# A change to a kernel

A Trainium2 kernel in raw Bass. Each change is traced through the code before it is run; then its result is given, and at the end why.

## The inputs

From the reference program:

~~~python
D_MODEL = 1024
BATCH = 1
SEQ = 512
DEPTH = 2
HEAD_DIM = 64
NSA_HEADS = 8
NSA_KV_HEADS = 2
NSA_GROUP = NSA_HEADS // NSA_KV_HEADS
SB_HEADS = 8
CMP_BLOCK = 32
CMP_STRIDE = 16
SLC_BLOCK = 64
SLC_TOPK = 16
WINDOW = 512
WIN_QBLOCK = 128
SLC_QCHUNK = 64
SB_QBLOCK = 128
D_FF = 2816
CONV_WIDTH = 3
ROPE_THETA = 10000.0
RMS_EPS = 1e-6
NEG_INF = -1e30
FORCE_BONUS = 1e4
NSA_WIDTH = NSA_HEADS * HEAD_DIM
KV_WIDTH = NSA_KV_HEADS * HEAD_DIM
SB_WIDTH = SB_HEADS * HEAD_DIM
IN_SPLITS = (NSA_WIDTH, 6 * KV_WIDTH, 3 * NSA_HEADS, 3 * SB_WIDTH, 2 * D_MODEL)
IN_WIDTH = sum(IN_SPLITS)
DEPTH_2 = 1
NA_HEADS = 8
NA_WIDTH = NA_HEADS * HEAD_DIM
NA_ROWS = 8
NA_COLS = 16
GRID_W = 64
DIL_PAIRS = ((128, 1), (512, 4), (2048, 16))
NB_GROUPS = len(DIL_PAIRS)
NB_HEADS_PER_GROUP = 4
NB_HEADS = NB_GROUPS * NB_HEADS_PER_GROUP
NB_WIDTH = NB_HEADS * HEAD_DIM
ALIBI_MAX_EXP = 8.0
LOCAL_QBLOCK = 64
N_IN = 3 * NA_WIDTH + 3 * NB_WIDTH + 2 * D_MODEL
NORM_EPS = 1e-6
def setup_inputs(seed=0):
    out = dict(first_inputs(seed))
    for name, value in second_inputs(seed + 1).items():
        if name != "x":
            out[name + "_2"] = value
    return out
def setup_inputs(seed=0):
    import zlib
    import numpy as np
    out = dict(_drawn_inputs(seed))
    spreads = {}
    factors = {'ck_pe': 28.492,
     'ck_b1': 48.519,
     'cv_pe': 4.859,
     'cv_b1': 7.888,
     'conv_b': 4.051,
     'g_post_ffn': 3.237,
     'ffn1_pre_g_2': 3.345,
     'ffn1_post_g_2': 4.931,
     'na_rpb_2': 2.773,
     'mix_post_g_2': 2.782,
     'ffn2_pre_g_2': 3.945,
     'ffn2_post_g_2': 5.8}
    for name, (base, spread) in spreads.items():
        noise = np.random.default_rng([zlib.crc32(name.encode()), seed]).standard_normal(out[name].shape)
        drawn = base * np.exp(spread * noise) if base else spread * noise
        out[name] = jnp.asarray(drawn.astype(out[name].dtype))
    for name, factor in factors.items():
        out[name] = (out[name] * factor).astype(out[name].dtype)
    return out
~~~

## The kernel

This version passes the check below. Parts that the changes do not touch are left out, as marked.

~~~python
import concourse.bass as bass
from concourse import mybir
from contextlib import ExitStack
import numpy as np
P = 128
T = 512
D = 1024
KT = D // P
TT = T // P
HD = 64
FF = 2816
FT = FF // P
FH = FT // 2
DEPTH = 2
# ... lines 15 to 17 left out
NEG = -1e30
# ... lines 19 to 23 left out
VL = UL // 2
# ... lines 25 to 41 left out
WIN = 2 * P
NA_KIND, NA_COL, NA_V = (0, 1, 1, 2), (0, 8, 24, 32), ((0, 1), (4, 5), (5, 6), (2, 3))
# ... lines 44 to 50 left out
VG = 2 * P + 24
# ... lines 52 to 60 left out
def shape_constants():
# ... lines 62 to 79 left out
    mask = np.full((P, 3, 32), NEG, np.float32)
# ... lines 81 to 93 left out
def build(nc, A, consts, consts2, toep, out):
# ... lines 95 to 99 left out
    with ctx:
        def sem(name):
            return ctx.enter_context(nc.semaphore(name))
        def keep(name, shape, dt=f32):
            return ctx.enter_context(nc.sbuf_tensor(name, shape, dt))
# ... lines 105 to 107 left out
        ident_bf = keep("ident_bf", [P, P], bf16)
# ... lines 109 to 124 left out
        sq = keep("sq", [P, 2, T])
# ... lines 126 to 133 left out
        class Region:
# ... lines 135 to 138 left out
            def get(self, name, shape, dt=f32):
                return self.stack.enter_context(nc.sbuf_tensor(name, shape, dt))
# ... lines 141 to 212 left out
        with Region() as r:
# ... lines 214 to 235 left out
            with Region() as q:
# ... lines 237 to 244 left out
                obhi = q.get("obhi", [P, 6, T], f32r)
                oblo = q.get("oblo", [P, 6, T], f32r)
                with Region() as n:
                    aqT = n.get("aqT", [P, 4, T])
                    akT = n.get("akT", [P, 4, T])
                oahi = q.get("oahi", [P, 4, T], f32r)
                oalo = q.get("oalo", [P, 4, T], f32r)
                with Region() as n:
                    ob = n.get("ob", [P, 6, T])
                with Region() as n:
# ... lines 255 to 268 left out
                    with Region() as m:
                        avT = m.get("avT", [P, 4, T])
                        aP = m.get("aP", [P, 3, 2, WIN])
                        aPT = m.get("aPT", [P, 2, 2, WIN])
                        namask_bf = m.get("namask_bf", [P, 3, 32], bf16)
                        astat = m.get("astat", [P, 3, 32])
                with Region() as n:
                    y2hi = n.get("y2hi", [P, KT, T], f32r)
                    y2lo = n.get("y2lo", [P, KT, T], f32r)
                    ga2 = n.get("ga2", [P, T])
                    gb2 = n.get("gb2", [P, T])
# ... lines 280 to 282 left out
        pair = [ctx.enter_context(nc.psum_tensor(f"pair{i}", [P, 2, 512], f32)) for i in range(4)]
        bank = [pair[i // 2][:, i % 2, :] for i in range(8)]
        YSUM = bank[6]
# ... lines 286 to 289 left out
        tile_done = sem("tile_done")
        dve_read = sem("dve_read")
        SEMS = {}
        for name in """const_in const_rest const2_in table_in pos_in gp_in gp1_in gq_in zeros_set toep_zero toep_filled
            tables_t tables_copied ang_ready sin_done tables_ready negones_set
            tok_done sq0_done sq1_done half_set root1_done root2_done x_ready xg_ready turned hh_ready h_ready
            rs_ready rope_done k_exchanged cmp_in kvAB_ready v_ready v_ready_dve gate_ready
            cmp_hid cmp_act cmp_out cmp_ready cs_done cs_masked cs_exp cs_probs
            nsa_scores nsa_max nsa_exp nsa_scaled nsa_transposed nsa_copied nsa_pv nsa_ohi nsa_ofree
# ... lines 299 to 305 stand in the diff
            SEMS[name] = sem(name)
        S = type("Named", (), SEMS)
        NSA = [step for t in range(4) for step in [(t, None, None)] + [(t, b, i) for b in range(2) for i in range(TT)]]
        NSA_SCORES = [k for k, step in enumerate(NSA) if step[1] is not None]
        NSA_AT = {k: a for a, k in enumerate(NSA_SCORES)}
        NK, NA_ = len(NSA), len(NSA_SCORES)
        SBN = 4 * TT
# ... lines 313 to 317 left out
        DIL_UNITS = [(DEPTH * VL + u // 2, u % 2) for u in range(34, 43)]
        NA_UNITS = [(DEPTH * VL + u // 2, u % 2) for u in range(43, 49)]
        def held(s0, i):
            return (2 * s0 + i) % 4
        def at_unit(v, s0, j):
            return v + (s0 + j) // 2, (s0 + j) % 2
        def spare(hi, lo):
            return [t.rearrange("p k c -> p (k c)") for t in (hi, lo)]
        X_O, Y_O = spare(onhi[:, :, :], onlo[:, :, :]), spare(oshi[:, :, :], oslo[:, :, :])
        X_D, Y_D = spare(a1hi[:, 0:4], a1hi[:, 4:8]), spare(a1hi[:, 8:12], a1lo[:, 8:12])
        X_2, Y_2 = spare(oahi[:, :, :], oalo[:, :, :]), spare(obhi[:, 0:4], oblo[:, 0:4])
# ... lines 329 to 334 stand in the diff
            return (pair[u0 % 2], pair[1 - u0 % 2]) if q == 0 else (pair[2], pair[3])
        def pair_unit(u0, i, q):
            return DEPTH * VL + i + (u0 + 2 + q) // 2, (u0 + q) % 2
        def block_a(w, s, m, k):
            return by_k(w[:, s, :])[:, 4 * k:4 * k + 4, m * P:(m + 1) * P]
        def dil_cols(k, g, t, tiles):
# ... lines 341 to 343 left out
        w_in, w_in2 = A["w_in"], A["w_in_2"]
        @block.sync
        def _(sp):
            def unit(v, s, parts):
                sp.wait_ge(lo_ready, 2 * v + s + 1)
                for dst, src in parts:
                    sp.dma_start(dst, src).then_inc(w_loaded[s], 16)
            def wide(W, c0, s):
                src = W.rearrange("(k p) c -> p k c", p=P)[:, :, bass.ds(c0, 256)]
                dst = raw[:, s, :].rearrange("p (k c) -> p k c", k=8)
                return [(dst[:, 0:4], src[:, 0:4]), (dst[:, 4:8], src[:, 4:8])]
            def twin(Wa, ca, Wb, cb, s):
                dst = raw[:, s, :].rearrange("p (k t c) -> p k t c", k=8, t=2)
                return [(dst[:, :, i], W.rearrange("(k p) c -> p k c", p=P)[:, :, bass.ds(c, P)])
                        for i, (W, c) in enumerate(((Wa, ca), (Wb, cb)))]
            def valued(W, ks, s):
                k0, k1 = ks
                src = W[k0 * P:k1 * P, :].rearrange("(k p) c -> p k c", p=P)
                dst = raw[:, s, 0:(k1 - k0) * VG].rearrange("p (k c) -> p k c", k=k1 - k0)
                return [(dst[:, :, 0:P], src[:, :, 896:1024]), (dst[:, :, P:VG], src[:, :, 1152:1304])]
            def rows(W, c, ks, s):
# ... lines 365 to 377 left out
            def down(v, s0, W, gp, gq_to=None, gq=None, gp1_to=None):
                n = len(DOWN_PARTS)
                for j in range(2 * n):
                    vv, s = at_unit(v, s0, j)
                    unit(vv, s, rows(W, j // n, DOWN_PARTS[j % n], s))
                    if j == 2:
                        sp.wait_ge(tile_done, 4 * v + 2 * s0)
                        sp.dma_start(gp_d[:, :], row(gp)).then_inc(S.gp_in, 16)
                if gq is not None:
                    sp.wait_ge(tile_done, 4 * v + 2 * s0 + 2 * (n + 2))
                    sp.dma_start(gq_to[:, :], row(gq)).then_inc(S.gq_in, 16)
                    sp.dma_start(gp1_to[:, :], half_row(gp)).then_inc(S.gp1_in, 16)
            def gated(W, c0, Wp, kp, m, s):
                dst = raw[:, s, 0:(KT + kp) * P].rearrange("p (k c) -> p k c", k=KT + kp)
                return [(dst[:, 0:KT], W.rearrange("(k p) c -> p k c", p=P)[:, :, bass.ds(c0, P)]),
                        (dst[:, KT:KT + kp], Wp.rearrange("(k p) c -> p k c", p=P)[:, :, bass.ds(m * P, P)])]
            for i in range(TT):
                sp.dma_start(x[:, i, :], A["x"][0, i * P:(i + 1) * P, :]).then_inc(x_in[i], 16)
# ... lines 396 to 398 left out
            for l in range(DEPTH):
                for kv, name in enumerate(("ck", "cv")):
                    for d in range(2):
                        sp.dma_start(perows[:, 2 * l + kv, d * HD:(d + 1) * HD], A[name + "_pe"][l]).then_inc(S.table_in, 16)
                    sp.dma_start(cb1[kv * HD:(kv + 1) * HD, l:l + 1], A[name + "_b1"][l].rearrange("(p o) -> p o", o=1)).then_inc(S.table_in, 16)
# ... lines 404 to 408 left out
            for l in range(DEPTH):
                v0 = l * VL
                W = w_in[l]
# ... lines 412 to 419 left out
                for kv, name in enumerate(("ck", "cv")):
                    for d in range(2):
                        sp.dma_start(w1[d * HD:(d + 1) * HD, kv], A[name + "_w1"][l].rearrange("(p d) h -> d p h", d=HD)).then_inc(S.cmp_in, 16)
                    sp.dma_start(w2[kv * HD:(kv + 1) * HD, :], A[name + "_w2"][l]).then_inc(S.cmp_in, 16)
# ... lines 424 to 432 left out
                sp.dma_start(gp_o[:, :], row(A["g_post_mix"][l])).then_inc(S.gp_in, 16)
                sp.dma_start(gq_o[:, :], row(A["g_pre_ffn"][l])).then_inc(S.gq_in, 16)
                with sp.Fori(0, FH) as i:
                    for s in range(2):
                        unit(v0 + 16 + i, s, twin(A["w_up"][l], (2 * i + s) * P, A["w_up"][l], (2 * i + s) * P + FF, s))
                down(v0 + 27, 0, A["w_down"][l], A["g_post_ffn"][l], gq_d,
                     A["g_pre_mix"][l + 1] if l + 1 < DEPTH else A["ffn1_pre_g_2"][0], gp1_d)
            v2 = DEPTH * VL
            def na_tables(r):
                for h in range(8):
                    src = bass.AP(tensor=toep.tensor, offset=(15 * h + 7 - r) * TOEP, ap=[[BAND, 16], [TOEP, 8], [1, BAND]])
                    sp.dma_start(tab[16 * r:16 * r + 16, h], src).then_inc(S.tab_in, 16)
            def paired(u0, Wg, Wu):
                for q in range(2):
                    v, s = v2 + (u0 + q) // 2, (u0 + q) % 2
                    unit(v, s, twin(Wg, q * P, Wu, q * P, s))
                with sp.Fori(0, PAIRS) as i:
                    for q, W in enumerate((Wg, Wu)):
                        v, s = pair_unit(u0, i, q)
                        unit(v, s, wide(W, (2 * i + 2) * P, s))
            paired(0, A["ffn1_w_gate_2"][0], A["ffn1_w_up_2"][0])
            down(v2 + 11, 0, A["ffn1_w_down_2"][0], A["ffn1_post_g_2"][0], gq_f, A["mix_pre_g_2"][0], gp1_f)
            W = w_in2[0]
            for u, (v, s) in enumerate(DIL_UNITS):
                unit(v, s, wide(W, 1536 + 768 * (u % 3) + 256 * (u // 3), s))
                if u == 1:
                    sp.wait_ge(tile_done, 2 * (DEPTH * UL + 34))
                    sp.dma_start(cst2[:, :], consts2).then_inc(S.const2_in, 16)
                    sp.wait_ge(S.toep_filled, 16)
                if u >= 1:
                    na_tables(u - 1)
# ... lines 464 to 471 stand in the diff
            sp.dma_start(gq_2[:, :], row(A["ffn2_pre_g_2"][0])).then_inc(S.gq_in, 16)
            paired(69, A["ffn2_w_gate_2"][0], A["ffn2_w_up_2"][0])
            down(v2 + 45, 1, A["ffn2_w_down_2"][0], A["ffn2_post_g_2"][0])
            for i in range(TT):
                sp.wait_ge(S.x_ready, 4 * (2 * DEPTH + 2) + i + 1)
                sp.dma_start(out[0, i * P:(i + 1) * P, :], x[:, i, :]).then_inc(S.out_st, 16)
            sp.wait_ge(S.out_st, 16 * TT)
        @block.gpsimd
        def _(pool):
            pool.memset(warm[:, 0:1], 0.0).then_inc(lo_ready, 2)
            def rest(v, s):
                pool.wait_ge(hi_ready, 2 * v + s + 1)
                pool.tensor_tensor(wlo[:, s, :], raw[:, s, :], whi[:, s, :].bitcast(f32), ALU.subtract).then_inc(lo_ready, 1)
            def rest_in_pieces(u):
                v, s = u // 2, u % 2
                pool.wait_ge(hi_ready, u + 1)
                for c in range(0, 2048, PIECE):
                    o = pool.tensor_tensor(wlo[:, s, c:c + PIECE], raw[:, s, c:c + PIECE], whi[:, s, c:c + PIECE].bitcast(f32), ALU.subtract)
                o.then_inc(lo_ready, 1)
            def valued_rest(u):
                s = u % 2
                pool.wait_ge(hi_ready, u + 1)
                pool.tensor_tensor(wlo[:, s, 0:VN], raw[:, s, 0:VN], whi[:, s, 0:VN].bitcast(f32), ALU.subtract).then_inc(lo_ready, 1)
# ... lines 495 to 516 left out
            def sums_rest(u0, g):
                with pool.Fori(0, PAIRS) as i:
                    for q in range(2):
# ... lines 520 to 526 left out
                        pool.tensor_tensor(block_a(wlo, s, 1, 0), block_a(wlo_sum, s, 1, 0), block_a(whi, s, 1, 0).bitcast(f32),
                                           ALU.subtract).then_inc(lo_ready, 1)
            def spare_rest(u, to):
                hi, lo = to
                pool.wait_ge(hi_ready, u + 1)
                pool.tensor_tensor(lo, raw[:, u % 2, :], hi.bitcast(f32), ALU.subtract).then_inc(lo_ready, 1)
# ... lines 533 to 556 left out
        def _(act):
            def upper(v, s, first=False):
                act.wait_ge(w_loaded[s], 32 * (v + 1))
                if not first:
                    act.wait_ge(tile_done, 4 * v + 2 * s - 2)
                act.activation(whi[:, s, :], raw[:, s, :], ACT.Copy).then_inc(hi_ready, 1)
            def valued_upper(v, s):
                act.wait_ge(w_loaded[s], 32 * (v + 1))
                act.wait_ge(tile_done, 4 * v + 2 * s - 2)
                act.activation(whi[:, s, 0:VN], raw[:, s, 0:VN], ACT.Copy).then_inc(hi_ready, 1)
            def tile(v, s, mt):
                act.wait_ge(tile_done, 4 * v + 2 * s + mt + 1)
# ... lines 569 to 571 left out
            def token_done(v, s, b, c, i):
                if i < TT - 1:
                    act.wait_ge(S.tok_done, 6 * b + 3 * c + i + 1)
                else:
                    act.wait_ge(tile_done, 4 * v + 2 * s + 2)
# ... lines 577 to 601 left out
            def spare_upper(u, done, to):
                act.wait_ge(w_loaded[u % 2], 32 * (u // 2 + 1))
                act.wait_ge(tile_done, 2 * done)
                act.activation(to[0], raw[:, u % 2, :], ACT.Copy).then_inc(hi_ready, 1)
            def next_upper(u, done):
                act.wait_ge(w_loaded[u % 2], 32 * (u // 2 + 1))
                act.wait_ge(tile_done, 2 * done)
# ... lines 609 to 653 left out
            def merge(v, s, yb, gab, yn):
                act.wait_ge(S.y_set, yn + 1)
                for b, (vv, ss) in enumerate(((v, s), (v + s, 1 - s))):
                    tile(vv, ss, 0)
                    act.activation(gab[b][:, :], bank[2 * ss][:, :], ACT.Sigmoid).then_inc(S.gates_set, 1)
                    upper(vv + 1, ss)
                act.wait_ge(S.y_set, yn + 2)
                act.activation(yb, YSUM[:, :], ACT.Copy).then_inc(S.y2_hi, 1)
# ... lines 662 to 828 left out
            v2 = DEPTH * VL
            zero = lambda c: 0
            def paired(u0, g):
# ... lines 832 to 887 left out
                act.wait_ge(tile_done, 2 * (DEPTH * UL + u0 + 2))
# ... lines 889 to 931 left out
            for u in range(9):
# ... lines 933 to 954 left out
                if u == 4:
                    act.wait_ge(S.bqk_dve, 3)
                    act.activation(bv0[0:HD, 4:7], bv0[HD:P, 0:3], ACT.Copy).then_inc(S.bqk_act, 1)
# ... lines 958 to 976 left out
            def alpha_upper(t):
                act.wait_ge(S.alpha_used, t + 1)
                act.activation(obhi[:, t], bank[4 + t % 2][:, :], ACT.Copy).then_inc(S.ob_hi, 1)
            def na_exp(a):
                act.wait_ge(S.na_biased, a + 1)
# ... lines 982 to 984 left out
                o.then_inc(S.na_exp, 1)
            def turned_values(j):
                act.wait_ge(S.av_turned, j + 1)
                act.activation(av[:, j], bank[6][:, :], ACT.Copy).then_inc(S.av_act, 1)
            for u, (v, s) in enumerate(NA_UNITS):
                tile(v, s, 0)
                if u < 2:
                    act.activation(aqT[:, 2 * u].rearrange("p (i r c) -> p r i c", i=TT, r=8),
                                   bank[2 * s][:, :].rearrange("p (r i c) -> p r i c", i=TT, r=8), ACT.Copy, scale=QSCALE).then_inc(S.aqk_act, 1)
                else:
                    to = (avT, akT)[u // 2 - 1][:, 2 * (u % 2)]
                    act.activation(to.rearrange("p (c r) -> p r c", r=8), bank[2 * s][:, :].rearrange("p (r c) -> p r c", r=8), ACT.Copy).then_inc(S.aqk_act, 1)
# ... lines 997 to 1000 left out
                if u == 5:
                    turned_values(4)
                    na_exp(0)
# ... lines 1004 to 1006 left out
                upper(v + 1, s)
# ... lines 1008 to 1019 left out
                    alpha_upper(3)
                if u >= 4:
                    turned_values(4 * u - 14)
            def na_copy(a):
                act.wait_ge(S.na_transposed, a + 1)
                if a >= 2:
                    act.wait_ge(S.na_pv, a - 1)
# ... lines 1027 to 1042 stand in the diff
        @block.vector
        def _(dve):
            def tile(v, s, mt):
                dve.drain()
                dve.wait_ge(tile_done, 4 * v + 2 * s + mt + 1)
            def lower(m, i, s0):
                for h in range(2):
                    dve.wait_ge(S.hh_ready, 8 * m + 2 * i + h + 1)
                    dve.tensor_tensor(hl[:, 4 * h:4 * h + 4, i * P:(i + 1) * P], bank[4 * h + held(s0, i)][:, :].rearrange("p (k c) -> p k c", k=4),
                                      hh[:, 4 * h:4 * h + 4, i * P:(i + 1) * P].bitcast(f32), ALU.subtract).then_inc(S.h_ready, 1)
            def by_tokens(s0, n, b, gp, scale=1.0, xg=None, gq=None, gp1=None, gp1_n=0):
# ... lines 1054 to 1066 left out
                dve.drain().then_inc(dve_read, n)
# ... lines 1068 to 1104 left out
            def merged(v, s, yn, hi, lo, gab, first=None):
                for b, (vv, ss) in enumerate(((v, s), (v + s, 1 - s))):
                    tile(vv, ss, 1)
                    dve.wait_ge(S.gates_set, 2 * yn + b + 1)
                    at = first if first is not None and b == 0 else 2 * ss + 1
                    dve.tensor_tensor(tmp[:, b], bank[at][:, :], gab[b][:, :], ALU.mult).then_inc(dve_read, 1)
                dve.drain()
                dve.tensor_tensor(YSUM[:, :], tmp[:, 0], tmp[:, 1], ALU.add).then_inc(S.y_set, 1)
                dve.wait_ge(S.y2_hi, yn + 1)
                dve.tensor_tensor(lo, YSUM[:, :], hi.bitcast(f32), ALU.subtract).then_inc(S.y_ready, 1)
            dve.memset(eps[:, :], EPS)
            dve.memset(acc[:, :], 0.0).then_inc(S.zeros_set, 1)
            dve.memset(warm[:, 1:2], 0.0).then_inc(dve_read, 2)
            dve.memset(warm[:, 2:3], 0.0).then_inc(S.y_set, 1)
# ... lines 1119 to 1171 left out
            with dve.Fori(0, DEPTH) as l:
# ... lines 1173 to 1175 left out
                def roped(v, s, mt, scale, out, last_read):
# ... lines 1177 to 1180 left out
                    if last_read:
                        o.then_inc(dve_read, 1)
# ... lines 1183 to 1199 left out
                with_pe(kvB[:, 1], bank[1][:, :], 1, 16).then_inc(dve_read, 1)
                for mt in range(2):
                    roped(v0 + 1, 1, mt, 1.0, kT[:, mt], mt == 1)
                dve.drain().then_inc(dve_read, 2)
                dve.drain().then_inc(S.kvAB_ready, 1)
                tile(v0 + 2, 1, 1)
                dve.tensor_copy(nv[:, 2:4, :], pair[3][:, :, 0:2 * P]).then_inc(S.v_ready_dve, 1)
                def sb_qk(c, s):
                    tile(v0 + 3 + c, s, 1)
                    dve.tensor_scalar((sqT, skT)[c][:, 2 * s + 1], bank[2 * s + 1][:, :], QSCALE if c == 0 else 1.0, None, ALU.mult).then_inc(S.sqk_dve, 1)
                    dve.drain().then_inc(dve_read, 1)
                def sb_v(s):
                    tile(v0 + 5, s, 1)
                    dve.tensor_copy(sv[:, 2:4, s * 256:(s + 1) * 256], bank[7][:, :].rearrange("p (i c) -> p i c", i=2)).then_inc(S.sqk_dve, 1)
                    dve.drain().then_inc(dve_read, 1)
# ... lines 1215 to 1339 left out
            v2 = DEPTH * VL
            zero = lambda c: 0
            def paired(u0, g):
# ... lines 1343 to 1367 left out
                def raw_lower(i, q):
# ... lines 1369 to 1371 left out
                    dve.tensor_tensor(block_a(wlo, s, 1, 1), block_a(raw, s, 1, 1), block_a(whi, s, 1, 1).bitcast(f32), ALU.subtract).then_inc(S.raw_lo, 1)
                def whole_product(q):
# ... lines 1374 to 1377 left out
                    dve.drain().then_inc(dve_read, 1)
                def half_product(i, h):
# ... lines 1380 to 1384 left out
                    if h == 1:
                        dve.drain().then_inc(dve_read, 1)
# ... lines 1387 to 1401 left out
                def late(i, q, h):
                    n = N0 + 2 * i + q
                    part = quarters(u0, q)[h][:, 1 - h, 0:256]
                    if h:
                        v, s = pair_unit(u0, i, q)
                        dve.wait_ge(tile_done, 4 * v + 2 * s + 2)
# ... lines 1408 to 1410 left out
                    if h == 1 and q == 0:
                        dve.drain().then_inc(dve_read, 1)
                def product_lower(k):
                    dve.wait_ge(S.a2_hi, FT * g + k + 1)
                    dve.tensor_tensor(a2lo[:, k], a2[:, k], a2hi[:, k].bitcast(f32), ALU.subtract).then_inc(S.act_ready, 1)
# ... lines 1416 to 1432 left out
                dve.tensor_tensor(hsum[:, 1, 2], hsum_f[:, 1, 2], hsum[:, 0, 2].bitcast(f32), ALU.subtract).then_inc(S.hs_ready, 1)
# ... lines 1434 to 1443 left out
                dve.tensor_tensor(hsum[:, 1, 1], hsum_f[:, 1, 1], hsum[:, 0, 1].bitcast(f32), ALU.subtract).then_inc(S.hs_ready, 1)
# ... lines 1445 to 1513 left out
            for u in range(9):
# ... lines 1515 to 1528 left out
                dve.drain().then_inc(dve_read, 1)
                if u == 4:
                    dve.wait_ge(S.bqk_act, 3)
                    dve.tensor_copy(bv0[HD:P, 4:7], bv0[0:HD, 1:4]).then_inc(S.bqk_dve, 1)
            def dil_scale(a):
# ... lines 1534 to 1538 left out
                by = dil_cols(2, g, t, tiles).rearrange("p h (i o) -> p h i o", o=1).broadcast_to([P, 2, len(tiles), WIN // len(tiles)])
# ... lines 1540 to 1546 left out
            dve.tensor_tensor(lse[:, :], lse[:, :], bstat[:, 0, :], ALU.subtract).then_inc(S.lse_ready, 1)
            def alpha_lower(t):
                dve.wait_ge(S.alpha_b, t + 1)
                dve.tensor_tensor(bank[4 + t % 2][:, :], ob[:, t], bank[4 + t % 2][:, :], ALU.mult).then_inc(S.alpha_used, 1)
                dve.wait_ge(S.ob_hi, t + 1)
                dve.tensor_tensor(oblo[:, t], bank[4 + t % 2][:, :], obhi[:, t].bitcast(f32), ALU.subtract).then_inc(S.ob_ready, 1)
            def na_bias(a):
                t, i = a // TT, a % TT
                off = NA_COL[i] - 16 * i + 16
                dve.wait_ge(S.na_scores, a + 1)
# ... lines 1557 to 1563 stand in the diff
                dve.wait_ge(S.av_turned, j + 1)
                dve.tensor_copy(av[:, j], bank[7][:, :]).then_inc(S.av_dve, 1)
            for u, (v, s) in enumerate(NA_UNITS):
                if u == 3:
                    alpha_lower(0)
                    alpha_lower(1)
                if u == 4:
# ... lines 1571 to 1573 left out
                if u == 5:
                    turned_values(5)
                    dve.wait_ge(S.tab_in, 16 * TAB_DMAS)
                    na_bias(0)
                tile(v, s, 1)
                if u < 2:
                    dve.tensor_scalar(aqT[:, 2 * u + 1].rearrange("p (i r c) -> p r i c", i=TT, r=8),
                                      bank[2 * s + 1][:, :].rearrange("p (r i c) -> p r i c", i=TT, r=8), QSCALE, None, ALU.mult).then_inc(S.aqk_dve, 1)
                else:
                    to = (avT, akT)[u // 2 - 1][:, 2 * (u % 2) + 1]
                    dve.tensor_copy(to.rearrange("p (c r) -> p r c", r=8), bank[2 * s + 1][:, :].rearrange("p (r c) -> p r c", r=8)).then_inc(S.aqk_dve, 1)
                dve.drain().then_inc(dve_read, 1)
                if u == 0:
# ... lines 1587 to 1591 left out
                    for g in range(3):
                        o = dve.tensor_tensor(alp[:, g], lseT[:, g], mz[:, 0], ALU.subtract)
# ... lines 1594 to 1609 left out
                if u == 4:
                    dve.wait_ge(S.const2_in, 16)
                    dve.tensor_copy(namask_bf[:, :, :], C2("namask").rearrange("p (a c) -> p a c", a=3)).then_inc(S.namask_set, 1)
                    turned_values(3)
            def na_scale(a):
                dve.wait_ge(S.na_exp, a + 1)
                dve.reciprocal(astat[:, 2, 2 * a:2 * a + 2], astat[:, 1, 2 * a:2 * a + 2])
                dve.drain()
                for hf in range(2):
                    o = dve.tensor_scalar(aP[:, a % 3, hf], aP[:, a % 3, hf], astat[:, 2, 2 * a + hf:2 * a + hf + 1], None, ALU.mult)
# ... lines 1620 to 1637 stand in the diff
        @block.tensor
        def _(pe):
            wh = [whi[:, s, :] for s in range(2)]
            wl = [wlo[:, s, :] for s in range(2)]
            def opened(v, s):
                pe.wait_ge(lo_ready, 2 * v + s + 3)
                pe.wait_ge(dve_read, 2 * v + s + 1)
            def three(out, wt, inp, start, stop, swap=False):
                for a, b, first, last in ((0, 0, True, False), (0, 1, False, False), (1, 0, False, True)):
                    l, r = (inp[a], wt[b]) if swap else (wt[a], inp[b])
                    o = pe.matmul(out, l, r, start=start and first, stop=stop and last)
                return o
            def cols(s, pattern, k, c0, n, **sizes):
                return [w[s].rearrange("p (k c) -> p k c", k=pattern)[:, k, c0:c0 + n] for w in (wh, wl)]
            def dense(v, s, inp, nk, width, tiles, ready=None):
                opened(v, s)
                if ready is not None:
                    for j, (k, ki) in enumerate(tiles[0][1]):
                        ready(ki)
                        for b, _, c0 in tiles:
                            wt = [w[s][:, k * width + c0:k * width + c0 + P] for w in (wh, wl)]
                            o = three(bank[b][:, :], wt, [inp[0][:, ki], inp[1][:, ki]], j == 0, j == nk - 1)
                            if j == nk - 1:
                                o.then_inc(tile_done, 1)
                    return
                for b, ks, c0 in tiles:
                    for j, (k, ki) in enumerate(ks):
                        wt = [w[s][:, k * width + c0:k * width + c0 + P] for w in (wh, wl)]
                        o = three(bank[b][:, :], wt, [inp[0][:, ki], inp[1][:, ki]], j == 0, j == len(ks) - 1)
                    o.then_inc(tile_done, 1)
            H = (hh, hl)
# ... lines 1669 to 1671 left out
            def gated(v, s, src, nk, ready=None):
                opened(v, s)
                for b, at, inp, n in ((2 * s, 0, H, KT), (2 * s + 1, KT, src, nk)):
                    if ready is not None and at:
                        ready()
                    for k in range(n):
                        wt = [w[s][:, (at + k) * P:(at + k + 1) * P] for w in (wh, wl)]
                        o = three(bank[b][:, :], wt, [inp[0][:, k], inp[1][:, k]], k == 0, k == n - 1)
                    o.then_inc(tile_done, 1)
            def tokens_major(v, s, n, c0, outs, order=None):
                for i in range(TT):
                    b, at = outs(i)
                    for k in range(KT):
                        inp = [(t[:, k, i * P:(i + 1) * P] if order is None else order(t, k, i)) for t in H]
                        wt = [w[s][:, k * 256 + c0:k * 256 + c0 + n] for w in (wh, wl)]
                        o = three(bank[b][:, at:at + n], wt, inp, k == 0, k == KT - 1, swap=True)
                    yield i, o
            def v_tiles(v, s, order=None, between=None):
                opened(v, s)
                for i, o in tokens_major(v, s, 256, 0, lambda i: (2 * s + i // 2, (i % 2) * 256), order):
                    if i % 2 == 1:
                        o.then_inc(tile_done, 1)
# ... lines 1694 to 1700 left out
            def by_tokens(v, s0, parts, b, inp, ready, spares, xg=None):
                n = len(parts)
                for j in range(2 * n - 2):
# ... lines 1704 to 1708 left out
                    for i in range(TT):
                        if j == 0 and i == 2:
                            pe.wait_ge(dve_read, 2 * v + s0 + 2)
                        for k in range(k0, k1):
                            wt = [w[s][:, (k - k0) * 512:(k - k0 + 1) * 512] for w in (wh, wl)]
                            o = three(bank[4 * c + held(s0, i)][:, :], wt, [t[:, k, i * P:(i + 1) * P] for t in inp],
                                      k == 0, k == parts[-1][1] - 1, swap=True)
                        if i == TT - 1:
                            o.then_inc(tile_done, 2)
                        elif j % n == n - 1:
                            o.then_inc(S.tok_done, 1)
                for i in range(TT):
                    if i == 3 and xg is not None:
                        turn(b + 1, xg, s0, 0)
                    for j in range(2):
# ... lines 1724 to 1728 left out
                        for k in range(k0, k1):
                            wt = [w[:, (k - k0) * 512:(k - k0 + 1) * 512] for w in spares[j]]
# ... lines 1731 to 1734 left out
                    else:
                        o.then_inc(tile_done, 4)
# ... lines 1737 to 1743 left out
            def first_in_halves(v, s, m, xg):
                opened(v, s)
                for q in range(2):
                    for k in range(KT):
# ... lines 1748 to 1751 left out
                        for c in range(2):
                            wt = [w[s][:, k * 256 + c * P:k * 256 + c * P + P] for w in (wh, wl)]
                            o = three(bank[2 * s + c][:, 256 * q:256 * q + 256], wt, [t[:, k, 256 * q:256 * q + 256] for t in H], k == 0, k == KT - 1)
                            if q == 1 and k == KT - 1:
                                o.then_inc(tile_done, 1)
# ... lines 1757 to 1762 left out
            def add_zeros(b, start):
                return pe.matmul(bank[b][:, :].rearrange("p (a c) -> p a c", a=TT), zeros_bf[:, :],
                                 ident_bf[:, :].rearrange("p (o c) -> p o c", o=1).broadcast_to([P, TT, P]), start=start, stop=not start)
# ... lines 1766 to 1782 left out
            for l in range(DEPTH):
# ... lines 1784 to 1792 left out
                for s, (k0, k1) in enumerate(VG_PARTS):
                    opened(v0 + 2, s)
                    for i in range(TT):
                        for k in range(k0, k1):
                            wt = [w[s][:, (k - k0) * VG:(k - k0 + 1) * VG] for w in (wh, wl)]
                            o = three(pair[2 + i // 2][:, i % 2, 0:VG], wt, [t[:, k, i * P:(i + 1) * P] for t in H], k == 0, k == KT - 1, swap=True)
                    o.then_inc(tile_done, 2)
# ... lines 1800 to 1804 left out
                for p in range(CMPL):
                    for g in range(2):
                        rows = slice(g * HD, (g + 1) * HD)
# ... lines 1808 to 1829 left out
                for h in range(8):
                    rows = slice((h % 2) * HD, (h % 2 + 1) * HD)
# ... lines 1832 to 1836 left out
                def sb_v(t, j):
# ... lines 1838 to 1842 left out
                    for k in range(2 * (j % 4), 2 * (j % 4) + 2):
                        wt = [w[s][:, k * 256:k * 256 + 256] for w in (wh, wl)]
# ... lines 1845 to 1847 left out
                def nsa_score(a):
# ... lines 1849 to 1852 left out
                    for hf in range(2):
                        rows = slice(hf * HD, (hf + 1) * HD)
# ... lines 1855 to 1908 left out
                def z_scores(n):
# ... lines 1910 to 1912 left out
                    for hf in range(2):
                        rows = slice(hf * HD, (hf + 1) * HD)
# ... lines 1915 to 1947 left out
                def first_gated(c):
                    if c == 0:
                        opened(v0 + 6, 0)
                        pe.wait_ge(S.sqk_act, 6 * l + 6)
                        pe.wait_ge(S.sqk_dve, 6 * l + 6)
                    if c == KT:
                        pe.wait_ge(S.gate0_copied, l + 1)
                    inp, k, last = (H, c, KT - 1) if c < KT else ((onhi, onlo), c - KT, 3)
                    wt = [w[0][:, c * P:(c + 1) * P] for w in (wh, wl)]
                    o = three(bank[7][:, :], wt, [inp[0][:, k], inp[1][:, k]], k == 0, k == last)
                    if k == last:
                        o.then_inc(tile_done, 1)
# ... lines 1960 to 1971 left out
                gated(v0 + 6, 1, (oshi, oslo), 4, lambda: pe.wait_ge(S.so_lo, 4 * l + 4))
# ... lines 1973 to 1982 left out
            v2 = DEPTH * VL
            zero = lambda c: 0
            def paired(u0, m, g, xg):
# ... lines 1986 to 2002 left out
                def seven(i, q, first=False):
# ... lines 2004 to 2009 left out
                    product(A, weights(s, 0, 0), inputs(0, 0)).then_inc(S.prod_done, 1)
                    pe.wait_ge(S.hs_ready, 4 * g + 3)
                    product(B, weight_sum(q, 2), input_sum(1)).then_inc(S.prod_done, 1)
                    if q == 0:
                        pe.wait_ge(S.silu_done, FT * g + 2 * i + 2)
                        if first:
                            pe.wait_ge(dve_read, 2 * v + s + 2)
# ... lines 2017 to 2019 left out
                    product(A, weights(s, 0, 1), inputs(1, 0), False).then_inc(S.prod_done, 1)
# ... lines 2021 to 2024 left out
                    product(C_, weights(s, 1, 1), inputs(0, 1), False).then_inc(tile_done, 2)
# ... lines 2026 to 2040 left out
            def dil_score(a):
# ... lines 2042 to 2044 left out
                for m, i in enumerate(tiles):
                    k0, n = (BAND_KEY[i], WIN) if g == 0 else (P * i, P)
                    for hf in range(2):
                        rows = slice(hf * HD, (hf + 1) * HD)
# ... lines 2049 to 2072 left out
            def dil_values(a):
                g, t, i0, tiles = DIL[a]
                u = 2 * g + t
                if i0 == 0:
                    if u >= 2:
                        pe.wait_ge(S.ob_copied, u - 1)
                    add_zeros(6 + u % 2, True)
                pe.wait_ge(S.dil_copied, a + 1)
                for b in range(2):
                    i = i0 if g == 0 else tiles[b]
                    for hf in range(2):
                        cols_ = slice((2 * t + hf) * HD, (2 * t + hf + 1) * HD)
                        vt = bv0[:, BAND_V[i][b], cols_] if g == 0 else bv[:, g - 1, i, cols_]
                        o = pe.matmul(bank[6 + u % 2][hf * HD:(hf + 1) * HD, i * P:(i + 1) * P], vt, bPT[:, a % 2, hf, b * P:(b + 1) * P],
# ... lines 2087 to 2098 left out
            def grid(ap):
                return ap.rearrange("p (r c) -> p r c", r=8)
            def alpha_spread(t):
                if t >= 2:
                    pe.wait_ge(S.ob_ready, t - 1)
                pe.matmul(bank[4 + t % 2][:, :], C2("sel")[0:4, (t % 2) * P:(t % 2 + 1) * P], alp[:, t // 2], start=True, stop=True).then_inc(S.alpha_b, 1)
            def na_score(a):
                t, i = a // TT, a % TT
                if a >= 2:
# ... lines 2108 to 2117 stand in the diff
                    pe.wait_ge((S.av_act, S.av_dve)[j % 2], j // 2)
                for f in range(4):
                    o = pe.transpose(bank[6 + j % 2][:, f * P:(f + 1) * P], avT[:, f, 8 * V_COL[j]:8 * V_COL[j] + P], ident)
                o.then_inc(S.av_turned, 1)
            pe.wait_ge(S.dil_biased, ND)
            ks = [(k, k) for k in range(KT)]
            for u, (v, s) in enumerate(NA_UNITS):
                dense(v, s, H, KT, 256, [(2 * s, ks, 0)])
# ... lines 2126 to 2130 left out
                if u == 4:
                    alpha_spread(4)
                    alpha_spread(5)
                    pe.wait_ge(S.aqk_act, 4)
                    pe.wait_ge(S.aqk_dve, 4)
# ... lines 2136 to 2138 left out
                if u == 5:
                    turned_values(4)
                    turned_values(5)
                    pe.wait_ge(S.aqk_act, 5)
                    pe.wait_ge(S.aqk_dve, 5)
                    pe.wait_ge(S.namask_set, 1)
# ... lines 2145 to 2163 left out
            pe.wait_ge(S.aqk_act, 6)
            pe.wait_ge(S.aqk_dve, 6)
            def na_transpose(a):
                if a >= 2:
                    pe.wait_ge(S.na_copied, a - 1)
                elif a == 0:
                    pe.wait_ge(S.ob_ready, 6)
                pe.wait_ge(S.na_scaled, a + 1)
                for hf in range(2):
                    for b in range(2):
                        at = hf * WIN + b * P
                        o = pe.transpose(bank[4 + a % 2][:, at:at + P], aP[:, a % 3, hf, b * P:(b + 1) * P], ident)
                o.then_inc(S.na_transposed, 1)
# ... lines 2177 to 2210 stand in the diff
def kernel(**inputs):
    import concourse.bacc as bacc
    from concourse.bass_utils import run_bass_kernel_spmd
    nc = bacc.Bacc("TRN2", target_bir_lowering=False, num_devices=1)
    arrays, args = {}, {}
    for name, a in inputs.items():
# ... lines 2217 to 2224 left out
~~~

## The check

Each version is built for the chip and then run in the instruction-level simulator with its race detector on. The run must end, and the outputs must be finite and agree with the reference within bounds. A version can fail by a data race, a semaphore race, a deadlock, NaN or inf, wrong values, a read of memory that it has not written, or a refusal by the build. The simulator fills memory that was never written with NaN and refuses most reads of bytes that still belong to an earlier tile.

## Change 1, to the kernel above

~~~diff
--- before.py
+++ after.py
@@ -299,7 +299,7 @@
             sqk_act sqk_dve z_done l_done L_ready Ls_ready arg_done w_ready spv_done so_lo gate0_copied
             gates_set y_set y2_hi y_ready
             aff_done conv_done gelu_done act_mul act_hi_done act_ready
-            aqk_act aqk_dve av_turned av_act av_dve tab_in namask_set na_scores na_biased na_exp na_scaled na_transposed na_copied na_pv na_ohi na_ofree
+            aqk_act aqk_dve av_turned av_act av_dve tab_in namask_set na_scores na_biased na_exp na_scaled na_transposed na_copied na_pv na_ohi na_ofree gate2_copied
             bqk_act bqk_dve dtab_set dil_scores dil_biased dil_exp dil_scaled dil_transposed dil_copied dil_pv ob_copied ln_done lse_ready lseT_done lseT_ready mx_ready aexp_done
             hs_copied hs_set hs_hi hs_ready ws_set ws_hi raw_lo prod_done s1_done s2_done c22_done c_done silu_done mul_done a2_hi
             alpha_ready alpha_b alpha_used ob_hi ob_ready out_st""".split():
@@ -329,6 +329,8 @@
         X_F, Y_F = spare(a2lo[:, 0:4], a2lo[:, 4:8]), spare(a2lo[:, 8:12], a2hi[:, 8:12])
         def by_k(ap):
             return ap.rearrange("p (k c) -> p k c", k=KT)
+        def na_bank(a):
+            return pair[1][:, :, WIN * (a % 2):WIN * (a % 2) + WIN]
         def by_half(ap):
             return ap.rearrange("p (h c) -> p h c", h=2)
         def quarters(u0, q):
@@ -464,8 +466,8 @@
             for u, (v, s) in enumerate(NA_UNITS):
                 unit(v, s, wide(W, (0, 1024, 512)[u // 2] + 256 * (u % 2), s))
             with sp.Fori(0, KT) as m:
-                unit(v2 + 24 + m, 1, gated(W, (m + 30) * P, A["w_branch_a_2"][0], 4, m, 1))
-                unit(v2 + 25 + m, 0, gated(W, (m + 38) * P, A["w_branch_b_2"][0], 6, m, 0))
+                unit(v2 + 24 + m, 1, gated(W, (m + 38) * P, A["w_branch_b_2"][0], 6, m, 1))
+                unit(v2 + 25 + m, 0, gated(W, (m + 30) * P, A["w_branch_a_2"][0], 4, m, 0))
             out_proj(v2 + 32, 1, A["w_out_2"][0])
             sp.wait_ge(tile_done, 2 * (DEPTH * UL + 65))
             sp.dma_start(gp_2[:, :], row(A["mix_post_g_2"][0])).then_inc(S.gp_in, 16)
@@ -1027,16 +1029,24 @@
                 act.activation(aPT[:, a % 2], bank[4 + a % 2][:, :].rearrange("p (h c) -> p h c", h=2), ACT.Copy).then_inc(S.na_copied, 1)
             def na_upper(t):
                 act.wait_ge(S.na_pv, 4 * t + 4)
-                act.activation(oahi[:, t], bank[6 + t % 2][:, :], ACT.Copy).then_inc(S.na_ohi, 1)
+                act.activation(oahi[:, t], bank[6][:, :], ACT.Copy).then_inc(S.na_ohi, 1)
             for a in range(16):
                 if a + 1 < 16:
                     na_exp(a + 1)
                 na_copy(a)
-                if a % 4 == 2 and a > 4:
+                if a % 4 == 0 and a > 0:
                     na_upper(a // 4 - 1)
             na_upper(3)
-            with act.Fori(0, KT) as m:
-                merge(v2 + 24 + m, 1, y2hi[:, bass.ds(m, 1)].rearrange("p o t -> p (o t)"), (ga2, gb2), 8 * DEPTH + m)
+            act.wait_ge(S.gate2_copied, 1)
+            act.activation(ga2[:, :], sq[:, 0], ACT.Sigmoid).then_inc(S.gates_set, 1)
+            upper(v2 + 25, 1)
+            tile(v2 + 25, 0, 0)
+            act.activation(gb2[:, :], bank[0][:, :], ACT.Sigmoid).then_inc(S.gates_set, 1)
+            upper(v2 + 26, 0)
+            act.wait_ge(S.y_set, 8 * DEPTH + 2)
+            act.activation(y2hi[:, 0], YSUM[:, :], ACT.Copy).then_inc(S.y2_hi, 1)
+            with act.Fori(0, KT - 1) as m:
+                merge(v2 + 25 + m, 1, y2hi[:, bass.ds(m + 1, 1)].rearrange("p o t -> p (o t)"), (ga2, gb2), 8 * DEPTH + 1 + m)
             by_tokens(v2 + 32, 1, len(OUT_PARTS), 2 * DEPTH + 1, X_2, Y_2)
             paired(69, 1)
             by_tokens(v2 + 45, 1, len(DOWN_PARTS), 2 * DEPTH + 2, X_F, Y_F, last=True)
@@ -1557,7 +1567,7 @@
                 if a >= 3:
                     dve.wait_ge(S.na_transposed, a - 2)
                 for hf in range(2):
-                    o = dve.tensor_tensor_reduce(aP[:, a % 3, hf].rearrange("p (c r) -> p c r", r=8), pair[(a + 1) % 2][:, hf, 0:WIN].rearrange("p (c r) -> p c r", r=8),
+                    o = dve.tensor_tensor_reduce(aP[:, a % 3, hf].rearrange("p (c r) -> p c r", r=8), na_bank(a)[:, hf].rearrange("p (c r) -> p c r", r=8),
                                                  tab[:, 2 * t + hf, :, off:off + 32].rearrange("p r c -> p c r"), -1.0, 3e38, ALU.add, ALU.min, astat[:, 0, 2 * a + hf:2 * a + hf + 1])
                 o.then_inc(S.na_biased, 1)
             def turned_values(j):
@@ -1620,18 +1630,22 @@
                 o.then_inc(S.na_scaled, 1)
             def na_lower(t):
                 dve.wait_ge(S.na_ohi, t + 1)
-                dve.tensor_tensor(oalo[:, t], bank[6 + t % 2][:, :], oahi[:, t].bitcast(f32), ALU.subtract).then_inc(S.na_ofree, 1)
+                dve.tensor_tensor(oalo[:, t], bank[6][:, :], oahi[:, t].bitcast(f32), ALU.subtract).then_inc(S.na_ofree, 1)
             na_bias(1)
             for a in range(16):
                 na_scale(a)
+                if a % 4 == 0 and a > 0:
+                    na_lower(a // 4 - 1)
                 if a + 2 < 16:
                     na_bias(a + 2)
-                if a % 4 == 3 and a > 4:
-                    na_lower(a // 4 - 1)
+                if a == 10:
+                    tile(v2 + 24, 1, 0)
+                    dve.tensor_copy(sq[:, 0], bank[0][:, :]).then_inc(S.gate2_copied, 1)
             na_lower(3)
-            with dve.Fori(0, KT) as m:
-                merged(v2 + 24 + m, 1, 8 * DEPTH + m, y2hi[:, bass.ds(m, 1)].rearrange("p o t -> p (o t)"),
-                       y2lo[:, bass.ds(m, 1)].rearrange("p o t -> p (o t)"), (ga2, gb2))
+            merged(v2 + 24, 1, 8 * DEPTH, y2hi[:, 0], y2lo[:, 0], (ga2, gb2), 1)
+            with dve.Fori(0, KT - 1) as m:
+                merged(v2 + 25 + m, 1, 8 * DEPTH + 1 + m, y2hi[:, bass.ds(m + 1, 1)].rearrange("p o t -> p (o t)"),
+                       y2lo[:, bass.ds(m + 1, 1)].rearrange("p o t -> p (o t)"), (ga2, gb2))
             by_tokens(1, 4, 2 * DEPTH + 1, gp_2, 1.0, xg_2, gq_2)
             paired(69, 1)
             by_tokens(1, 12, 2 * DEPTH + 2, gp_d, 0.5)
@@ -2108,10 +2122,10 @@
                     pe.wait_ge(S.na_biased, a - 1)
                 for hf in range(2):
                     rows = slice(hf * HD, (hf + 1) * HD)
-                    pe.matmul(pair[(a + 1) % 2][:, hf, 0:WIN], aqT[rows, t, i * P:(i + 1) * P], akT[rows, t, 8 * NA_COL[i]:8 * NA_COL[i] + WIN], start=True, stop=False)
+                    pe.matmul(na_bank(a)[:, hf], aqT[rows, t, i * P:(i + 1) * P], akT[rows, t, 8 * NA_COL[i]:8 * NA_COL[i] + WIN], start=True, stop=False)
                 for hf in range(2):
                     mask = namask_bf[:, NA_KIND[i]].rearrange("p (c o) -> p c o", o=1).broadcast_to([P, 32, 8])
-                    o = pe.matmul(pair[(a + 1) % 2][:, hf, 0:WIN].rearrange("p (c r) -> p c r", r=8), ident_bf[:, :], mask, start=False, stop=True)
+                    o = pe.matmul(na_bank(a)[:, hf].rearrange("p (c r) -> p c r", r=8), ident_bf[:, :], mask, start=False, stop=True)
                 o.then_inc(S.na_scores, 1)
             def turned_values(j):
                 if j >= 2:
@@ -2177,34 +2191,44 @@
             def na_values(a):
                 t, i = a // TT, a % TT
                 if i == 0:
-                    if t >= 2:
-                        pe.wait_ge(S.na_ofree, t - 1)
-                    add_zeros(6 + t % 2, True)
+                    if t >= 1:
+                        pe.wait_ge(S.na_ofree, t)
+                    add_zeros(6, True)
                 pe.wait_ge(S.na_copied, a + 1)
                 for b in range(2):
                     for hf in range(2):
                         h = 2 * t + hf
-                        o = pe.matmul(grid(bank[6 + t % 2][hf * HD:(hf + 1) * HD, :])[:, :, 16 * i:16 * i + 16],
+                        o = pe.matmul(grid(bank[6][hf * HD:(hf + 1) * HD, :])[:, :, 16 * i:16 * i + 16],
                                       av[:, NA_V[i][b], h * HD:(h + 1) * HD], aPT[:, a % 2, hf, b * P:(b + 1) * P], start=False, stop=i == TT - 1 and b == 1)
                 o.then_inc(S.na_pv, 1)
+            def first_gated(c):
+                if c == 0:
+                    opened(v2 + 24, 1)
+                inp, k, b, last = (H, c, 0, KT - 1) if c < KT else ((obhi, oblo), c - KT, 1, 5)
+                wt = [w[1][:, c * P:(c + 1) * P] for w in (wh, wl)]
+                o = three(bank[b][:, :], wt, [inp[0][:, k], inp[1][:, k]], k == 0, k == last)
+                if k == last:
+                    o.then_inc(tile_done, 1)
             na_score(1)
             pe.wait_ge(S.av_act, 4)
             pe.wait_ge(S.av_dve, 3)
+            pe.wait_ge(S.ob_ready, 6)
             for a in range(-1, 16):
                 if 2 <= a + 3 < 16:
                     na_score(a + 3)
+                if 0 <= a + 1 < KT + 6:
+                    first_gated(a + 1)
                 if a + 1 < 16:
                     na_transpose(a + 1)
                 if a >= 0:
                     na_values(a)
             pe.wait_ge(S.na_biased, 16)
             pe.wait_ge(S.na_ofree, 4)
-            gated(v2 + 24, 1, (oahi, oalo), 4)
-            pe.wait_ge(S.ob_ready, 6)
+            pe.wait_ge(S.gate2_copied, 1)
+            gated(v2 + 25, 0, (oahi, oalo), 4, lambda: pe.wait_ge(dve_read, 2 * (v2 + 25) + 2))
             with pe.Fori(0, KT - 1) as m:
-                gated(v2 + 25 + m, 0, (obhi, oblo), 6)
-                gated(v2 + 25 + m, 1, (oahi, oalo), 4)
-            gated(v2 + 32, 0, (obhi, oblo), 6)
+                gated(v2 + 25 + m, 1, (obhi, oblo), 6)
+                gated(v2 + 26 + m, 0, (oahi, oalo), 4)
             by_tokens(v2 + 32, 1, OUT_PARTS, 2 * DEPTH + 1, (y2hi, y2lo), y_tiles(8 * DEPTH), (X_2, Y_2), xg_2)
             paired(69, 6, 1, xg_2)
             by_tokens(v2 + 45, 1, DOWN_PARTS, 2 * DEPTH + 2, (a2hi, a2lo), act_tiles(FT * (DEPTH + 1)), (X_F, Y_F))
~~~

### Trace

1. The hunks in order.
 - Semaphore list: new `gate2_copied`.
 - `na_bank(a)`: columns 256·(a%2) to +256 of `pair[1]`, so banks 2 and 3 for every `a`.
 - SP: branch b (38.., kp 6) goes to slot 1 and branch a (30.., kp 4) to slot 0.
 - ACT: `na_upper` reads only bank 6 and runs at a = 4, 8, 12; the first merge is peeled, with its gate taken from `sq[:, 0]`; the loop shrinks to KT-1.
 - DVE: `na_bias` reads `na_bank(a)`; `na_lower` reads bank 6 at a = 4, 8, 12; a copy of bank 0 to `sq[:, 0]` at a = 10; the first `merged` is peeled with `first=1`.
 - PE: scores go to `na_bank`; values go to bank 6; `first_gated` runs in banks 0 and 1 inside the loop; the gated loop is reordered.

2. Are the weights consistent? With kp=6 a unit fills (8+6)·128 = 1792 of 2048 columns. `first_gated` reads slot 1 with `(obhi, oblo)` and last index 5. `gated(v2 + 25, 0, (oahi, oalo), 4, ...)` reads slot 0. The loop takes (25+m, 1) with ob and (26+m, 0) with oa, ending at (32, 0). SP, PE, ACT and DVE agree, and two summed products may swap order.

3. Does `first_gated` open legally? Unit (v2+24, 1) has offset 49 from 2·v2. `opened` needs `lo_ready` 2·v2+52 and `dve_read` 2·v2+50; with the two initial counts, that means units through offset 47 have been read. The unit at offset 48 left banks 0 and 1 to ACT and DVE; `pe.wait_ge(S.aqk_act, 6)` and `pe.wait_ge(S.aqk_dve, 6)` stand before the loop and cover those reads. The ob operands are covered by `pe.wait_ge(S.ob_ready, 6)`. The upper half of this weight unit comes from ACT's `upper(v + 1, s)` at u = 4, before the loop.

4. Trips of `first_gated`: c=0 at a=-1; c=7 at a=6 raises `tile_done` to 4·v2+99; c=8..13 at a=7..12 fill bank 1, and the last raises it to 4·v2+100. DVE's `tile(v2 + 24, 1, 0)` at a=10 needs 99. Of DVE, PE at a=6 waits only for work DVE did earlier (`na_score(9)` needs bias 7, `na_transpose(7)` needs scale 7, both issued before DVE's a=10 stop). No cycle is found there. DVE reads bank 0 while PE writes bank 1, so those two are apart.

5. Is bank 0 or 1 overwritten too soon by `gated(v2 + 25, 0)`? Bank 0 is held back by `pe.wait_ge(S.gate2_copied, 1)`. Bank 1 is held by the lambda's `dve_read` 2·(v2+25)+2, which needs the increment of the peeled `merged`, b=0, reading `at` = 1. That read needs `tile_done` 100 and `gates_set` 2·yn+1; ACT gives the latter after `gate2_copied`. The chain ends.

6. Can the single values bank deadlock? For t=1: PE `na_values(4)` waits `na_ofree` 1. DVE reaches `na_lower(0)` at a=4 after `na_scale(4)`, waiting for `na_ohi` 1. ACT's `na_upper(0)` follows `na_exp(5)` and `na_copy(4)` and waits `na_pv` 4. `na_exp(5)` needs bias 5, issued at DVE's a=3; `na_copy(4)` needs transpose 4, which PE issues at a=3 with `na_values(3)`. All of these precede the blocked instruction. At t=3 the pattern repeats with 12. Earlier turned values in banks 6 and 7 are covered by `av_act` 4 and `av_dve` 3.

7. Do the peeled ACT lines write live memory? `ga2` may reuse bytes of `avT`, `aP` or `astat`. Before it ACT runs `na_upper(3)`, which waits `na_pv` 16, hence after the last transpose, scale and values. `sq` is a kept buffer; DVE writes it before ACT reads it, by `gate2_copied`. Its earlier norm uses are not printed. YSUM is bank 6, which DVE writes after its own `na_lower(3)`. The yn counts run 8·DEPTH, then 8·DEPTH+1+m, eight in all as before.

8. Is accumulation in the shared score banks sound? `na_score(a)` issues start=True into banks 2 and 3, then both mask matmuls, before `na_score(a+1)` starts. The Trainium skill's PSUM page says a start clears written bits for the whole 2 KiB bank but not data. The earlier group is already complete, so its values survive. Reuse of the same half by score a waits `na_biased` a-1, so bias a-2 has read it.

9. Does a wait separate score a from bias a-1? Formerly adjacent scores used different pairs; now both lie in banks 2 and 3. Score a waits only for `na_biased` >= a-1, meaning biases 0 to a-2. Score 1 against bias 0: DVE's `aqk_dve` 6 comes after `na_bias(0)` in its queue, so that pair is probably held.
 Score 2: PE waits `na_biased` 1, which bias 0 meets. DVE may be in `na_bias(1)`, reading columns 256 to 511 of bank 2 and then 3, while PE writes columns 0 to 255 of the same banks.

10. A middle trip, to see whether another chain closes this: score 8 is issued at PE a=5, after `na_transpose(5)` and `na_values(4)`. Transpose 5 proves scale 5 finished. On DVE, scale 5 is followed by `na_bias(7)`. `na_values(4)` needs copy 4 and `na_ofree` 1, both earlier than bias 7. Score 8 itself asks `na_biased` 7, so only biases 0 to 6. Between scale 5 and bias 7 DVE has no other work, so bias 7 falls near PE's transpose 5, values 4 and score 8. Nothing orders bias 7 with score 8. The last case, score 15 against bias 14, is the same: `na_biased` 14 covers biases 0 to 13.

11. Are disjoint columns enough? The PSUM page says that a TensorE write and a VectorE read in one bank and quadrant at once collide even at different addresses, with wrong data for the reader; the guard must be by bank, not by address. Both accesses span all 128 partitions. The suspicion of step 9 stays open.

12. Weighing: weights, counts, slots, the peeled merge and the single bank 6 hold, and no deadlock appears. The one fault is `na_bank`: from score 2 on, PE writes banks 2 and 3 while DVE may read the other half, with no semaphore between. Byte ranges do not overlap, so a checker that works by bytes alone would let it through; the check as stated counts PSUM bank conflicts as races. The forecast is a data race in the form of a bank conflict.

Verdict before the run: it fails with a data race (chance of passing: 35 in 100).

### Result

The version failed with a data race.

~~~text
PsumBankConflict: PSUM bank conflict (core 0): PE WRITE(pair1) and the earlier DVE READ(pair1) both use PSUM bank 2, partitions 0-31, and nothing orders them: the earlier instruction is DVE instruction #1693 and engine PE is only synchronized with DVE instructions through #1692.
Prior Instruction I-5978 : DVE TENSOR_TENSOR_REDUCE_ADD_MIN wait:S[na_scores]>=2 out=[dt.float32@aP_set+512:[[1536, 128], [1, 256]], dt.float32@astat_set+2:[[96, 128], [1, 1]]] in=[dt.float32@pair1_set+256:[[1024, 128], [1, 256]], dt.float32@tab_set+8:[[3072, 128], [1, 32], [48, 8]], 300000000000000000000000000000000000000, -1] isa_opcode=175 verify=True op_name=TENSOR_TENSOR_REDUCE_ADD_MIN rd1_en=True subdim=0 shape=CustomDveShape.STT imm2=0.0 row=1 perf_max=0 stateful=False 
Current Instruction I-15084 :  PE Matmult wait:S[na_biased]>=1 out=[dt.float32@pair1_set:[[1024, 128], [1, 256]]] in=[dt.float32@akT_set+192:[[2048, 64], [1, 256]], dt.float32@aqT_set+256:[[2048, 64], [1, 128]]] start_tensor_calc=True stop_tensor_calc=False tile_size=(64, 128) tile_position=(0, 0) 
~~~

## Trying a fix

Step 9 found it: the DVE read waiting `na_scores` >= 2 is `na_bias(1)` at `pair1_set+256`; the PE write waiting `na_biased` >= 1 is score 2, in bank 2. Score a must wait for bias a-1; whole-bank alternation would mix row tiles.

~~~diff
--- before.py
+++ after.py
@@ -2119,6 +2119,6 @@
             def na_score(a):
                 t, i = a // TT, a % TT
-                if a >= 2:
-                    pe.wait_ge(S.na_biased, a - 1)
+                if a >= 1:
+                    pe.wait_ge(S.na_biased, a)
                 for hf in range(2):
                     rows = slice(hf * HD, (hf + 1) * HD)
~~~

Each score then follows every earlier bias, so no read of banks 2 and 3 overlaps the next write. The risk is a cycle: score a+3 needs bias a+2, which DVE issues after scale a and at most `na_lower`; both need only PE work of earlier trips. The next transpose already needs scale a+1, behind that same bias. A fault later in the peeled merge, or in the use of `sq`, may still show. Chance of passing: 85 in 100.

The patched version passed the check.

The run confirms that score a's wait for biases 0 to a-1 closes the conflict; the patched version was not run on a chip. It cures the fault. Given up is overlap of a score with the bias just before it. The transpose later in that trip already waited behind the same bias, so the wait is new only for the score and for the gated step between them. Alternating pairs would need the early gate and product moved out of banks 0 and 1.

## Why change 1 failed

In the passing kernel `pair[(a + 1) % 2]` gave neighbouring scores different pairs, so the last reader of score a's banks was bias a-2 and the old wait was enough. The rule comes from the message and from the Trainium skill's PSUM page: a guard must go by bank and quadrant, not by address. On a chip an overlap in time raises `PSUM_COLLISION` and mostly gives the reader wrong data (not run).

The trace in hindsight. The forecast was right. Step 9 decided it, with the very pair that the message names. Step 10's recount holds too. One clause of step 12 is not borne out by the text: the check as printed names data races and does not mention PSUM bank conflicts. It is the result that shows a bank conflict counted as a data race.

Step 7 rested on left-out lines for the earlier uses of `sq` and on a guess about which bytes `ga2` reuses. The patched version keeps the single values bank 6, the copy into `sq`, the peeled merge and the early gate and product in banks 0 and 1, so the simulator accepts those there, steps 3 to 5 included.

To carry over. When a change moves double-buffered PSUM tiles from alternating banks into two column halves of the same bank, recheck each reuse wait by bank and quadrant: where the writer and the reader of the other half are different engines and share a quadrant, something must order those two as well. Here that is a wait of the writer for that reader.
